# A change to a kernel

A Trainium2 kernel in raw Bass. Each change is traced through the code before it is run; then its result is given, and at the end why.

## The inputs

From the reference program:

~~~python
D_MODEL = 1024
BATCH = 1
SEQ = 256
DEPTH = 1
DEC_BATCH = 8
DEC_SEQ = 4
PAST_LEN = 2048
PAGE_SIZE = 128
HEAD_DIM = 64
N_ATT_HEADS = 12
ATT_WIDTH = N_ATT_HEADS * HEAD_DIM
CONV_GROUPS = 4
CONV_WIDTH = D_MODEL - ATT_WIDTH
CONV_K = 3
DILATION_PATTERNS = ((128, 1), (512, 4), (2048, 16))
WINDOW_MAX = max(w for w, _ in DILATION_PATTERNS)
Q_BLOCK = 128
ROPE_THETA = 10000.0
N_EXPERTS = 32
TOP_K = 4
D_FF = D_MODEL
SWIGLU_ALPHA = 1.702
SWIGLU_LIMIT = 7.0
MOE_BLOCK = 128
NORM_EPS = 1e-6
NEG_INF = -1e30
IN_PROJ_WIDTH = 3 * ATT_WIDTH + 3 * CONV_WIDTH
IN_SPLITS = (ATT_WIDTH, 2 * ATT_WIDTH, 3 * ATT_WIDTH,
             3 * ATT_WIDTH + CONV_WIDTH, 3 * ATT_WIDTH + 2 * CONV_WIDTH)
kernel_name = 'hybrid_dilated_attn_shortconv_moe_step'
_drawn_inputs = setup_inputs
def setup_inputs(seed: int = 0) -> dict:
    key = jax.random.key(seed)
    ks = jax.random.split(key, 32)
    f32 = jnp.float32
    wbuf = min(WINDOW_MAX, PAST_LEN)
    def nrm(k, shape, scale=1.0):
        return jax.random.normal(k, shape, f32) * scale
    L = DEPTH
    return {
        'x_prompt': nrm(ks[0], (BATCH, SEQ, D_MODEL)),
        'x_sample': nrm(ks[1], (DEC_BATCH, DEC_SEQ, D_MODEL)),
        'cache_k': nrm(ks[2], (L, DEC_BATCH, wbuf, N_ATT_HEADS, HEAD_DIM)),
        'cache_v': nrm(ks[3], (L, DEC_BATCH, wbuf, N_ATT_HEADS, HEAD_DIM)),
        'state_conv': nrm(ks[4], (L, DEC_BATCH, CONV_K - 1, CONV_WIDTH)),
        'c_prompt': nrm(ks[5], (BATCH, D_MODEL)),
        'c_sample': nrm(ks[6], (DEC_BATCH, D_MODEL)),
        'w_ada': nrm(ks[7], (L, D_MODEL, 6 * D_MODEL), D_MODEL ** -0.5),
        'b_ada': nrm(ks[8], (L, 6 * D_MODEL), 0.02),
        'g_norm_mix': 1.0 + nrm(ks[9], (L, D_MODEL), 0.02),
        'w_in': nrm(ks[10], (L, D_MODEL, IN_PROJ_WIDTH), D_MODEL ** -0.5),
        'conv_w': nrm(ks[11], (L, CONV_K, CONV_WIDTH), CONV_K ** -0.5),
        'g_attn_out': 1.0 + nrm(ks[12], (L, ATT_WIDTH), 0.02),
        'g_conv_out': 1.0 + nrm(ks[13], (L, CONV_WIDTH), 0.02),
        'w_out': nrm(ks[14], (L, D_MODEL, D_MODEL), D_MODEL ** -0.5),
        'g_norm_ffn': 1.0 + nrm(ks[15], (L, D_MODEL), 0.02),
        'w_router': nrm(ks[16], (L, D_MODEL, N_EXPERTS), D_MODEL ** -0.5),
        'b_router': nrm(ks[17], (L, N_EXPERTS), 0.01),
        'w_gate': nrm(ks[18], (L, N_EXPERTS, D_MODEL, D_FF), D_MODEL ** -0.5),
        'b_gate': nrm(ks[19], (L, N_EXPERTS, D_FF), 0.01),
        'w_up': nrm(ks[20], (L, N_EXPERTS, D_MODEL, D_FF), D_MODEL ** -0.5),
        'b_up': nrm(ks[21], (L, N_EXPERTS, D_FF), 0.01),
        'w_down': nrm(ks[22], (L, N_EXPERTS, D_FF, D_MODEL), D_FF ** -0.5),
        'b_down': nrm(ks[23], (L, N_EXPERTS, D_MODEL), 0.01),
        'g_final': 1.0 + nrm(ks[24], (D_MODEL,), 0.02),
    }
def setup_inputs(seed=0):
    import zlib
    import numpy as np
    out = dict(_drawn_inputs(seed))
    spreads = {}
    factors = {'g_conv_out': 3.043,
     'b_router': 4.713,
     'b_gate': 21.771,
     'b_up': 27.427,
     'b_down': 25.168,
     'g_final': 8.153,
     'g_attn_out': 3.022}
    for name, (base, spread) in spreads.items():
        noise = np.random.default_rng([zlib.crc32(name.encode()), seed]).standard_normal(out[name].shape)
        drawn = base * np.exp(spread * noise) if base else spread * noise
        out[name] = __import__('jax').numpy.asarray(drawn.astype(out[name].dtype))
    for name, factor in factors.items():
        out[name] = (out[name] * factor).astype(out[name].dtype)
    return out
~~~

## The kernel

This version passes the check below. Parts that the changes do not touch are left out, as marked.

~~~python
import math
from contextlib import ExitStack
import concourse.bass as bass
from concourse import mybir
F32 = mybir.dt.float32
I32 = mybir.dt.int32
U32 = mybir.dt.uint32
ALU = mybir.AluOpType
ACT = mybir.ActivationFunctionType
AX = mybir.AxisListType
ds = bass.ds
P = 128
# ... lines 13 to 18 left out
NT = SEQ + NSAMP
# ... lines 20 to 27 left out
NEXP = 32
TOPK = 4
# ... lines 30 to 52 left out
TOK_TILES = ((0, 128), (128, 128), (256, 32))
ROWS = 32
STAGES = 4
XTRA = STAGES * PIECE
SOLO = 3
TURNS = NEXP + 1 + SOLO
PAIR = 2
NB = PAIR * TURNS
# ... lines 61 to 71 left out
MOVED = -10000.0
def program(nc, x_prompt, x_sample, cache_k, cache_v, state_conv, c_prompt, c_sample,
# ... lines 74 to 78 left out
    with ctx:
        def sb(name, shape, dt=F32):
            return ctx.enter_context(nc.sbuf_tensor(name, shape, dt))
        def sem(name):
            return ctx.enter_context(nc.semaphore(name))
# ... lines 84 to 137 left out
        GT = view(o, NT); o += NT
        gsT = view(o, NT); o += NT
        tri = view(o, P); o += P
        iota = view(o, NT); o += NT
# ... lines 142 to 144 left out
        idxf = view(o, 3, TOPK); o += 3 * TOPK
        gates = view(o, 3, TOPK); o += 3 * TOPK
        gsum = view(o, 4); o += 4
        sel = view(o, 3, NEXP); o += 3 * NEXP
# ... lines 149 to 153 left out
        heavy_row = view(o, TURNS); o += TURNS
        sg0 = view(o, 256); o += 256
        assert o <= o_s - XTRA, (o, o_s)
        c_part, c_cnt, c_more, c_one, c_off, c_heavy, c_light, c_first, c_end, c_free, c_rows, c_key, c_rank, c_others, c_rest = (
            col[:, i:i + 1] for i in range(15))
        o = o_s
        eq4 = view(o, 3 * TOPK * NEXP); o += 3 * TOPK * NEXP
        G = view(o, 3, NEXP); o += 3 * NEXP
        gs = view(o, 3, NEXP); o += 3 * NEXP
        hotg = [view(o_s + NT * i, NT) for i in range(PAIR)]
        assert o_s + PAIR * NT <= o
        place = view(o, 3, NB); o += 3 * NB
        gate_of = view(o, 3, NB); o += 3 * NB
        own_b = view(o, ROWS); o += ROWS
        hot = view(o, 3, PAIR * ROWS); o += 3 * PAIR * ROWS
        top_rows = view(o, PAIR * GW); o += PAIR * GW
        posm = view(o, 3, NEXP); o += 3 * NEXP
        own2 = view(o, NB); o += NB
        own = view(o, TURNS); o += TURNS
        own1 = view(o, TURNS); o += TURNS
        starts = view(o, TURNS); o += TURNS
        less = view(o, NB); o += NB
        order = view(o, TURNS); o += TURNS
        ahead = view(o, NEXP); o += NEXP
        top3 = view(o, SOLO); o += SOLO
        top_more = view(o, SOLO); o += SOLO
        x_top = view(o, SOLO); o += SOLO
        c_from = [view(o + i, 1) for i in range(SOLO)]; o += SOLO
        c_sum = view(o, 1); o += 1
        odds = view(o, SOLO); o += SOLO
        c_open = view(o, 1); o += 1
        jump = view(o, 24); o += 24
# ... lines 186 to 190 left out
        xrows = [top_rows[:, GW * i:GW * (i + 1)] for i in range(PAIR)]
        tok_of = [x[:, GW - 3:GW - 2] for x in xrows]
        gate_col = [xrows[i][:, GW - 2 + i:GW - 1 + i] for i in range(PAIR)]
        ident = sb("ident", [P, P])
        ones = sb("ones", [P, P])
# ... lines 196 to 214 left out
        ps = ctx.enter_context(nc.psum_tensor("ps", [P, 8, 512], F32))
# ... lines 216 to 218 left out
        piece_in = [sem(f"piece_in{s}") for s in range(SLOTS)]
        pieces_used = sem("pieces_used")
        pe_passed = sem("pe_passed")
        in_rows = sem("in_rows")
        in_x = sem("in_x")
        in_tab = sem("in_tab")
        in_moe = sem("in_moe")
        mods_copied, mods_T, mods_ready = (sem(n) for n in (
            "mods_copied", "mods_T", "mods_ready"))
        s_max = sem("s_max")
        piece_used = [sem(f"piece_used{i}") for i in range(PAIR)]
        logits_T, logits_copied = sem("logits_T"), sem("logits_copied")
        sqrt_loaded = sem("sqrt_loaded")
        k_in = [sem(f"k_in{c}") for c in range(CHUNKS)]
        v_in = sem("v_in")
        k_used = sem("k_used")
        v_used = sem("v_used")
        out_kv = sem("out_kv")
        out_end = sem("out_end")
        dve_step = sem("dve_step")
        (vec_T, vec_copied, x_T, x_copied, silu, c_T, c_copied, c_sig,
# ... lines 240 to 244 left out
         logits_made, h2_T, h2_copied, selected, places_made, gates_T,
         gates_less_max, gates_exp, x2_ready, y_copied, z_made, z_copied,
         bcu_made, bcu_copied, k_stored, conv_stored) = (sem(n) for n in (
# ... lines 248 to 253 left out
            "logits_made", "h2_T", "h2_copied", "selected", "places_made", "gates_T",
            "gates_less_max", "gates_exp", "x2_ready", "y_copied", "z_made", "z_copied",
            "bcu_made", "bcu_copied", "k_stored", "conv_stored"))
        kt_copied_a, kt_copied_d = sem("kt_copied_a"), sem("kt_copied_d")
        st_made, qb_zero, qb_made, qb_ready, s_made, s_masked, s_neg, s_exp, s_recip = (sem(n) for n in (
            "st_made", "qb_zero", "qb_made", "qb_ready", "s_made", "s_masked", "s_neg", "s_exp", "s_recip"))
        pt_made, pt_copied, o_scaled, o_T, o_copied = (sem(n) for n in (
            "pt_made", "pt_copied", "o_scaled", "o_T", "o_copied"))
        hot_ready, x_made, x_copied_rows, xT_made, xe_ready = (sem(n) for n in (
            "hot_ready", "x_made", "x_copied_rows", "xT_made", "xe_ready"))
        g_clipped, g_sig, u_clipped, glu, act_ready, act_T, actT_ready, ye_ready = (sem(n) for n in (
            "g_clipped", "g_sig", "u_clipped", "glu", "act_ready", "act_T", "actT_ready", "ye_ready"))
        hotg_ready, comb_made, acc_added = (sem(n) for n in (
            "hotg_ready", "comb_made", "acc_added"))
        consts_made, over_ready, ranks_made, starts_ready, heavy_made, free_ready, order_made, own_ready = (sem(n) for n in (
            "consts_made", "over_ready", "ranks_made", "starts_ready", "heavy_made", "free_ready", "order_made", "own_ready"))
        gs_ready, gsT_made, gsT_ready = sem("gs_ready"), sem("gsT_made"), sem("gsT_ready")
        places_T, blk_made, blk_ready = (sem(n) for n in (
# ... lines 272 to 277 stand in the diff
        wait_passed = pe_passed
        counts = {}
        def step(ins, signal, by=1):
            ins.then_inc(signal, by)
            counts[signal.name] = counts.get(signal.name, 0) + by
            return counts[signal.name]
# ... lines 284 to 291 left out
        def units(b):
            return (1,) if isinstance(b, int) and b < 2 * SOLO and b % 2 else (0, 1)
        def before(b):
            return sum(len(units(c)) for c in range(b)) if isinstance(b, int) else 2 * b - SOLO
        def stream(b):
            return sum(units(c) == (0, 1) for c in range(b)) if isinstance(b, int) else b - SOLO
        def pair_turn(n):
            return [b for b in range(TURNS) if len(units(b)) == 2][n] if isinstance(n, int) else n + SOLO
        STREAMS = stream(TURNS)
        def done(b, i):
            return before(b) + units(b).index(i) + 1
        stage_at = [SLOTS * PIECE + TABS + o_s - XTRA + HALF * i for i in range(8)] + [SLOTS * PIECE + HALF * i for i in range(2)]
        def buffer(p):
            return mem[:, stage_at[HOME[p]]:stage_at[HOME[p]] + HALF]
        def landed(p, n):
            mine = loads(p)
            return 16 * len(mine) * n + (16 * (mine.index(p) + 1) + 16 * len(range(HOME[p], FRONT_PIECES, SLOTS)))
        acc_h = acc.rearrange("p (q h) n -> p q h n", h=2)
        def bank_pair(b, w):
            return ps[:, b:b + 2, :].rearrange("p b c -> p (b c)")[:, 0:w]
        @block.sync
        def _(sp):
            for row, src in ((0, b_ada), (48, g_norm_mix), (56, g_norm_ffn), (64, g_final),
                             (72, g_attn_out), (78, g_conv_out), (80, conv_w)):
                flat = src if len(src.shape) == 1 else src.rearrange(
# ... lines 317 to 323 left out
            sp.dma_start(ident[:, :], c_ident).then_inc(in_rows, 16)
# ... lines 325 to 394 left out
            for n in range(SOLO):
                expert(n)
            with sp.Fori(SOLO, STREAMS) as n:
                expert(n)
        @block.gpsimd
        def _(pool):
# ... lines 401 to 415 left out
            for dst, src in ((brow[0:NEXP, :], b_gate[0]), (brow[NEXP:2 * NEXP, :], b_up[0]),
# ... lines 417 to 419 left out
                             (brrow[0:1, :], b_router), (iota, c_iota), (tri, c_tri)):
# ... lines 421 to 440 left out
            pool.dma_start(fin_row, g_final.rearrange("(o d) -> o d", o=1).to_broadcast([P, D])).then_inc(fin_in, 16)
# ... lines 442 to 451 left out
        def _(te):
            tr = te.transpose
            def take_wait():
                te.sem_inc(pe_passed, 1)
            def mm(out, a, b, first, last):
                return te.matmul(out, a, b, start=first, stop=last)
# ... lines 458 to 593 left out
            def keys_T(s, c):
# ... lines 595 to 603 left out
                for hp in range(PAIRS):
                    last = tr(ps[:, b + hp // 4, (hp % 4) * P:(hp % 4 + 1) * P], K[:, c, hp * P:(hp + 1) * P], ident[:, :])
                last.then_inc(k_used, 1)
            def scores_of(out, keys):
                for o in range(2):
                    for j in range(SETS):
                        half, jp = divmod(j, 2)
                        last = mm(out(j), qb[:, 2 * j + o, :], keys(3 * half + jp + o), o == 0, o == 1)
# ... lines 612 to 630 left out
            def probs_T(s):
# ... lines 632 to 635 left out
                for c in range(CHUNKS):
                    tr(ps[:, 4 + 3 * (c // 4), (c % 4) * P:(c % 4 + 1) * P], sP[:, c * P:(c + 1) * P], ident[:, :])
                tr(ps[0:NSAMP, 7, 384:512], sP[:, KEYS:KEYS + NSAMP], ident[:, :]).then_inc(pt_made, 1)
            def values(s):
# ... lines 640 to 643 left out
                for c in range(CHUNKS):
                    for j in range(SETS):
                        mm(ps[32 * j:32 * j + 32, 4, 0:w], PT[:, c, 32 * j:32 * j + 32],
                           V[:, c, w * j:w * j + w], c == 0, False)
                for j in range(SETS):
                    last = mm(ps[32 * j:32 * j + 32, 4, 0:w], PT[0:NSAMP, CHUNKS, 32 * j:32 * j + 32],
                              Z[0:NSAMP, 2, 2 * ATT + w * j:2 * ATT + w * j + w], False, True)
                last.then_inc(v_used, 1)
            def outputs_T(s):
                te.wait_ge(o_scaled, s + 1)
                take_wait()
                for i in range(HPS):
                    for a in range(2):
                        last = mm(ps[a * HD:(a + 1) * HD, 7, i * P:(i + 1) * P], o_sb[:, i * HD:(i + 1) * HD],
                                  ident[:, :], True, True)
# ... lines 659 to 685 left out
            for c in range(KD):
# ... lines 687 to 692 left out
                for k in range(KD):
                    if c == 0:
                        te.wait_ge(cat_ready, k + 1)
                    last = mm(ps[:, b, 0:NT], w[:, k, (c % 2) * P:(c % 2 + 1) * P], hT[:, k, :], k == 0, k == KD - 1)
                last.then_inc(pieces_used if c % 2 else mix_made, 1)
            te.wait_ge(in_moe, 16 * 9)
            step(mm(ps[:, 0, 0:1], tri[:, :], ones[:, 0:1], True, True), consts_made)
            sumsq(scratch, range(KD), 1, x1_ss, x1_sq)
            for k in range(KD):
                te.wait_ge(h2_ready, k + 1)
                last = mm(ps[0:NEXP, 2, 0:NT], wr[:, k, :], hT[:, k, :], k == 0, k == KD - 1)
            step(last, logits_T)
            te.wait_ge(logits_copied, 1)
            for t, (t0, tn) in enumerate(TOK_TILES):
                mm(ps[0:tn, 2, t * 32:(t + 1) * 32], GT[0:NEXP, t0:t0 + tn], ident[0:NEXP, 0:NEXP], True, False)
                last = mm(ps[0:tn, 2, t * 32:(t + 1) * 32], ones[0:1, 0:tn], brrow[0:1, :], False, True)
            step(last, logits_made)
            for t, (t0, tn) in enumerate(TOK_TILES):
                for j in range(2):
                    b = 3 + (2 * t + j) % 4
                    if t == 2:
                        te.wait_ge(h2_copied, j + 1)
                    for k in range(4):
                        last = tr(ps[0:tn, b, k * P:(k + 1) * P], hT[:, 4 * j + k, t0:t0 + tn], ident[:, :])
# ... lines 717 to 729 stand in the diff
            te.wait_ge(over_ready, 3)
# ... lines 731 to 745 stand in the diff
            te.wait_ge(gates_T, 1)
            te.wait_ge(gsT_ready, 1)
            for t, (t0, tn) in enumerate(TOK_TILES):
                mm(ps[0:tn, 5, NB * t:NB * (t + 1)], gsT[0:NEXP, t0:t0 + tn], own2[0:NEXP, :], True, False)
# ... lines 750 to 756 stand in the diff
                if (not isinstance(b, int) or b > 0) and i in units(b - 1):
                    te.wait_ge(u_clipped, done(b - 1, i))
                for t in range(3):
                    for q in range(4):
                        last = mm(ps[q * 32:(q + 1) * 32, 2 + i, 0:GW], hot[:, t, i * ROWS:(i + 1) * ROWS], h2tok[:, t, q, :],
                                  t == 0, t == 2)
                last.then_inc(x_made, 1)
            def gather_T(b, i):
                te.wait_ge(x_copied_rows, done(b, i))
                for c in range(2):
                    last = tr(ps[:, 2 + i, c * P:(c + 1) * P], xrows[i][:, c * P:(c + 1) * P], ident[:, :])
                last.then_inc(xT_made, 1)
            def piece(b, j, i, x, bank):
                n = stream(b)
                q1 = j % 4
                for c in range(2):
# ... lines 773 to 780 left out
                    for q in range(4):
                        last = mm(ps[32 * q:32 * q + 32, bank + i, 0:256], x[i][:, c * P + 32 * q1:c * P + 32 * q1 + 32],
# ... lines 783 to 789 left out
            def biases(b):
                for q in range(4):
                    for i in units(b):
                        for u in range(2):
                            r = slice((2 * i + u) * NEXP, (2 * i + u + 1) * NEXP)
                            mm(ps[32 * q:32 * q + 32, 2 * u + i, 0:256], own_b[r, :], brow[r, q * 256:(q + 1) * 256], True, False)
            def act_rows_T(b, i):
# ... lines 797 to 799 left out
                for c in range(2):
                    last = tr(ps[:, 4 + i, c * P:(c + 1) * P], tu[i][:, c * P:(c + 1) * P], ident[:, :])
                last.then_inc(act_T, 1)
            def combine(b, h):
# ... lines 804 to 807 left out
                for i in units(b):
                    for q in range(4):
                        last = mm(ps[:, 4 + q, 0:NT], ye[i][32 * q:32 * q + 32, h * P:(h + 1) * P], hotg[i][32 * q:32 * q + 32, :],
                                  i == units(b)[0], i == 1)
                last.then_inc(comb_made, 1)
            def bias_sums(h):
                if h > 0:
                    te.wait_ge(acc_added, h)
                for q in range(4):
                    k = 2 * q + h
                    last = mm(ps[:, 4 + q, 0:NT], bdown[0:NEXP, k * P:(k + 1) * P], GT[0:NEXP, :], True, True)
# ... lines 819 to 823 left out
            def turn(b, last=False):
# ... lines 825 to 828 left out
                for u, pieces in enumerate((GATE, UP)):
# ... lines 830 to 846 left out
            for b in range(2 * SOLO + 1):
                turn(b)
            with te.Fori(2 * SOLO + 1, TURNS - 1) as b:
                turn(b)
            turn(TURNS - 1, last=True)
            combine(TURNS - 1, 0)
            combine(TURNS - 1, 1)
            for t, (t0, tn) in enumerate(TOK_TILES):
                for k in range(KD):
                    te.wait_ge(x2_ready, k + 1)
                    last = tr(ps[0:tn, 2 * t + k // 4, (k % 4) * P:(k % 4 + 1) * P], xT[:, k, t0:t0 + tn], ident[:, :])
                step(last, x2_T)
        @block.vector
        def _(ve):
            def go(ins, signal=dve_step):
                ve.wait_ge(signal, step(ins, signal))
            def TT(out, a, b, op):
                return ve.tensor_tensor(out, a, b, op)
            go(ve.memset(ones[:, :], 1.0))
# ... lines 866 to 872 left out
            go(TT(crow[0:9, :], crow[0:9, :], csig[0:9, :], ALU.mult), silu)
# ... lines 874 to 940 left out
            go(TT(hT[:, KA:KD, :], hT[:, KA:KD, :], BCU[:, 0:2, :], ALU.mult), conv_done)
            blocks = ((0, 128), (128, 256))
            def p_mask(h):
# ... lines 944 to 948 left out
                for i, (c0, cn) in enumerate(blocks):
                    go(ve.tensor_reduce(stat[:, 4 * (h % 3) + i:4 * (h % 3) + i + 1], b[:, c0:c0 + cn], AX.X, ALU.max,
                                        negate=True), p_max)
            def p_norm(h):
# ... lines 953 to 955 left out
                for i, (c0, cn) in enumerate(blocks):
# ... lines 957 to 981 left out
            def v_mask_recent(s):
# ... lines 983 to 987 left out
                ve.tensor_reduce(stat[:, 12:13], sP[:, 0:512], AX.X, ALU.max, negate=True).then_inc(s_max, 1)
            def v_mask(s):
# ... lines 990 to 995 left out
                ve.tensor_reduce(stat[:, 13:14], sP[:, 512:KEYS + NSAMP], AX.X, ALU.max, negate=True).then_inc(s_max, 1)
                ve.wait_ge(s_max, 2 * s + 2)
                TT(stat[:, 8:9], stat[:, 12:13], stat[:, 13:14], ALU.min).then_inc(s_neg, 1)
# ... lines 999 to 1039 left out
            def residual(k, src, f, name):
# ... lines 1041 to 1043 left out
                go(TT(t.rearrange("p (s t) -> p s t", t=TS), src[:, SEQ:NT].rearrange("p (s t) -> p s t", t=TS),
                      mods[:, f + k, 1:9].unsqueeze(2).to_broadcast([P, NSEQ, TS]), ALU.mult))
                go(TT(xT[:, k, SEQ:NT], xT[:, k, SEQ:NT], t, ALU.add), name)
# ... lines 1047 to 1052 left out
                residual(k, ps[:, 2 + k % 6, 0:NT], 16, x1_ready)
            ve.wait_ge(consts_made, 1)
            go(ve.tensor_copy(c_part, ps[:, 0, 0:1]))
            for t, (t0, tn) in enumerate(TOK_TILES):
# ... lines 1057 to 1072 stand in the diff
                scaled = step(ve.scalar_tensor_tensor(hT[:, k, 0:SEQ], xT[:, k, 0:SEQ], gs2[:, k, 0:1], rstd2[:, 0:SEQ],
                                                      ALU.mult, ALU.mult), dve_step)
                if k:
                    ve.wait_ge(dve_step, scaled - 1)
                    step(ve.tensor_scalar(hT[:, k - 1, 0:SEQ], hT[:, k - 1, 0:SEQ], mods[:, 24 + k - 1, 0:1], None,
                                          ALU.add), h2_ready)
            ve.wait_ge(dve_step, scaled)
            go(ve.tensor_scalar(hT[:, KD - 1, 0:SEQ], hT[:, KD - 1, 0:SEQ], mods[:, 24 + KD - 1, 0:1], None, ALU.add), h2_ready)
            go(ve.memset(idxf, -1.0))
            go(ve.memset(gates, 0.0))
# ... lines 1083 to 1088 stand in the diff
                    n = step(op(t, tn), signal)
                ve.wait_ge(signal, n)
            tiles(lambda t, tn: ve.tensor_copy(logit[0:tn, t, :], ps[0:tn, 2, t * 32:(t + 1) * 32]))
            tiles(lambda t, tn: ve.max(top8[0:tn, t, :], logit[0:tn, t, :]))
            tiles(lambda t, tn: ve.tensor_scalar(gates[0:tn, t, :], top8[0:tn, t, 0:TOPK], top8[0:tn, t, 0:1], None,
# ... lines 1094 to 1114 stand in the diff
            go(ve.tensor_scalar(c_others[0:NEXP, :], c_rank[0:NEXP, :], float(SOLO), c_more[0:NEXP, :], ALU.is_ge, ALU.mult))
            go(ve.tensor_scalar(top_more[0:NEXP, :], iota[0:NEXP, 0:SOLO], c_rank[0:NEXP, :], c_more[0:NEXP, :],
# ... lines 1117 to 1127 stand in the diff
            for i in range(SOLO):
                if i > 0:
                    go(TT(c_sum[0:NEXP, :], c_from[i - 1][0:NEXP, :], x_top[0:NEXP, i:i + 1], ALU.add))
                    at = c_sum[0:NEXP, :]
                go(ve.scalar_tensor_tensor(jumps[0:NEXP, :], iota[0:NEXP, 0:24], at, jump[0:NEXP, :], ALU.is_lt, ALU.mult))
                go(ve.tensor_reduce(c_from[i][0:NEXP, :], jumps[0:NEXP, :], AX.X, ALU.add))
            go(ve.scalar_tensor_tensor(c_first[0:NEXP, :], ps[0:NEXP, 2, 0:1], c_from[2][0:NEXP, :], c_rest[0:NEXP, :], ALU.add, ALU.mult))
            for i in range(1, SOLO):
                go(ve.scalar_tensor_tensor(c_first[0:NEXP, :], top3[0:NEXP, i:i + 1], c_from[i - 1][0:NEXP, :], c_first[0:NEXP, :],
                                           ALU.mult, ALU.add))
            go(ve.scalar_tensor_tensor(c_heavy[0:NEXP, :], c_one[0:NEXP, :], 500.0, c_first[0:NEXP, :], ALU.mult, ALU.add))
# ... lines 1139 to 1144 stand in the diff
            go(ve.scalar_tensor_tensor(own2[0:NEXP, TURNS:NB], iota[0:NEXP, 0:TURNS], c_end[0:NEXP, :], own1[0:NEXP, :],
                                       ALU.is_lt, ALU.mult), own_ready)
            go(ve.tensor_scalar(c_rows[0:NEXP, :], c_first[0:NEXP, :], float(ROWS), None, ALU.mult))
            ve.wait_ge(order_made, 1)
            go(ve.scalar_tensor_tensor(own2[0:NEXP, 0:TURNS], ps[0:NEXP, 3, 0:TURNS], c_light[0:NEXP, :], starts[0:NEXP, :],
                                       ALU.is_equal, ALU.add), own_ready)
            ve.wait_ge(blk_made, 1)
            go(ve.tensor_copy(exp_row[0:1, :].bitcast(I32), ps[0:1, 0, 0:TURNS]), blk_ready)
            go(ve.tensor_copy(heavy_row[0:1, :].bitcast(I32), ps[0:1, 0, 64:64 + TURNS]), blk_ready)
# ... lines 1154 to 1161 stand in the diff
                                  ps[0:tn, 5, 256 + NB * t:256 + NB * (t + 1)].rearrange("p (o t) -> p o t", o=PAIR)))
            def add_up(b, h):
                ve.wait_ge(comb_made, 2 * b + 3 + h)
                ve.wait_ge(acc_added, 2 * b + 1 + h)
                TT(acc_h[:, :, h, :], acc_h[:, :, h, :], ps[:, 4:8, 0:NT], ALU.add).then_inc(acc_added, 1)
            def one_hot(b):
                at = place[:, :, PAIR * b:PAIR * (b + 1)] if isinstance(b, int) else place[:, :, ds(b * PAIR, PAIR)]
                TT(hot.rearrange("p t (o r) -> p t o r", o=PAIR),
                   iota[:, 0:ROWS].unsqueeze(1).unsqueeze(1).to_broadcast([P, 3, PAIR, ROWS]),
                   at.unsqueeze(3).to_broadcast([P, 3, PAIR, ROWS]), ALU.is_equal).then_inc(hot_ready, 1)
                at = gate_of[:, :, PAIR * b:PAIR * (b + 1)] if isinstance(b, int) else gate_of[:, :, ds(b * PAIR, PAIR)]
                ve.tensor_copy(h2tok[:, :, :, GW - 2:GW], at.unsqueeze(2).to_broadcast([P, 3, 4, PAIR])).then_inc(hot_ready, 1)
            def gated_rows(b):
                ve.wait_ge(x_copied_rows, before(b) + len(units(b)))
                ve.wait_ge(comb_made, 2 * b + 2)
                for i in units(b):
                    ve.tensor_scalar(hotg[i], iota, tok_of[i], gate_col[i], ALU.is_equal, ALU.mult).then_inc(hotg_ready, 1)
            def spread(b):
                at = own[:, b:b + 1] if isinstance(b, int) else own[:, ds(b, 1)]
                ve.tensor_copy(own_b, at.to_broadcast([P, ROWS])).then_inc(own_spread, 1)
            def total(b, h, first=False):
# ... lines 1183 to 1185 left out
                else:
                    ve.wait_ge(acc_added, 2 * b + (h - 1))
                    TT(acc_h[:, :, h, :], acc_h[:, :, h, :], ps[:, 4:8, 0:NT], ALU.add).then_inc(acc_added, 1)
            def turn(b, last=False):
# ... lines 1190 to 1196 left out
                for i in units(b):
                    ve.wait_ge(g_sig, done(b, i))
                    TT(sg[i], sg[i], tg[i], ALU.mult).then_inc(glu, 1)
# ... lines 1200 to 1215 left out
            for b in range(2 * SOLO + 1):
                turn(b)
            with ve.Fori(2 * SOLO + 1, TURNS - 1) as b:
                turn(b)
            turn(TURNS - 1, last=True)
            for h in range(2):
                total(TURNS, h)
            ve.wait_ge(acc_added, 2 * TURNS + 2)
            go(TT(samp(acc), samp(acc), per_seq(mods[:, 40:48, 1:9]), ALU.mult))
            go(TT(samp(xT), samp(xT), samp(acc), ALU.add))
# ... lines 1226 to 1229 left out
            for t, (t0, tn) in enumerate(TOK_TILES):
# ... lines 1231 to 1235 left out
        def _(se):
            def go(ins, signal):
                se.wait_ge(signal, step(ins, signal))
            def copy(out, in_, signal):
                return step(se.copy(out, in_), signal)
            se.wait_ge(in_rows, 16 * 11)
            go(se.activation(csig[0:9, :], crow[0:9, :], ACT.Sigmoid), c_sig)
            for k in range(KD):
                se.wait_ge(x_T, k + 1)
                copy(xT[:, k, :], ps[:, (k + 1) % 8, 0:NT], x_copied)
            se.wait_ge(x_copied, KD)
            def squares(src, name, ready=None, order=range(0, KD, 2)):
                for k in order:
# ... lines 1249 to 1260 left out
            def copy_mods(b, i, made):
# ... lines 1262 to 1264 left out
                copy(mod_rows, ps[:, b, :], mods_copied)
            copy_mods(0, 0, KD)
            for c in range(9):
                for t, (t0, tn) in enumerate(TOK_TILES):
# ... lines 1269 to 1273 left out
                    if t < 2:
                        copy(Z[:, t, c * 256:(c + 1) * 256], ps[:, b, 0:256], z_copied)
                    else:
                        for j in range(4):
                            copy(Z[0:tn, t, c * 256 + 64 * j:c * 256 + 64 * j + 64], ps[32 * j:32 * j + 32, b, 0:64], z_copied)
            for j in range(6):
# ... lines 1280 to 1283 left out
                copy(BCU[:, j, :], ps[:, 1 + j, 0:NT], bcu_copied)
            se.wait_ge(k_stored, 16 * 2)
            for hp in range(PAIRS):
# ... lines 1287 to 1289 left out
                copy(dst, ps[:, b, :].rearrange("p (i t c) -> p i t c", i=2, t=2), qk_copied)
            se.wait_ge(conv_rows_T, 1)
            copy(COT[0:NCS, :], ps[0:NCS, 0, 0:CONV], conv_rows)
            blocks = ((0, 128), (128, 256))
            def p_exp(h):
                b = pP[h % 3]
                se.wait_ge(p_max, 2 * (h) + 2)
                for i, (c0, cn) in enumerate(blocks):
# ... lines 1298 to 1300 left out
            def p_out(h):
                hp, a = h // 2, HD * (h % 2)
                se.wait_ge(p_out_made, h + 1)
                copy(hT[a:a + HD, hp, 0:SEQ], ps[a:a + HD, 5 + h % 2, 0:SEQ], p_out_copied)
            p_exp(0)
            for h in range(HEADS):
# ... lines 1307 to 1309 left out
                copy(pPT[h % 2], ps[:, 3 + h % 2, 0:384], p_T_copied)
# ... lines 1311 to 1313 left out
            def a_q_blocks(s):
# ... lines 1315 to 1320 left out
                se.copy(qb[:, :, 0:QR], src.rearrange("p (g r) -> p g r", r=QR)).then_inc(qb_ready, 1)
            def a_keys(s, c):
                se.wait_ge(k_used, CHUNKS * s + c + 1)
                b = 2 * (c % 2)
                if c < 2:
                    se.copy(KT[c % 2], bank_pair(b, ATT).rearrange("p (h n) -> p h n", n=P)).then_inc(kt_copied_a, 1)
                else:
                    se.copy(KT[c % 2][:, 4:6, :], ps[:, b + 1, 0:256].rearrange("p (h n) -> p h n", h=2)) \
# ... lines 1329 to 1332 left out
            def a_probs(s):
                se.wait_ge(pt_made, s + 1)
                se.copy(PT[:, 0:4, :], ps[:, 4, :].rearrange("p (c n) -> p c n", n=P)).then_inc(pt_copied, 1)
                se.copy(PT[:, 4:CHUNKS, :], ps[:, 7, 0:384].rearrange("p (c n) -> p c n", n=P)).then_inc(pt_copied, 1)
                se.copy(PT[0:NSAMP, CHUNKS, :], ps[0:NSAMP, 7, 384:512]).then_inc(pt_copied, 1)
# ... lines 1338 to 1361 left out
            squares(hT, cat_sq, order=(6, 0, 2, 4))
# ... lines 1363 to 1367 left out
            copy(GT[0:NEXP, :], ps[0:NEXP, 2, 0:NT], logits_copied)
            for t, (t0, tn) in enumerate(TOK_TILES):
                se.wait_ge(gates_less_max, t + 1)
                step(se.activation(gates[0:tn, t, :], gates[0:tn, t, :], ACT.Exp, accum_out=gsum[0:tn, t:t + 1]), gates_exp)
            se.wait_ge(moe_zeros, 1)
            for i in range(6):
                t, j = i // 2, i % 2
# ... lines 1375 to 1381 stand in the diff
            def where_to(n):
                t = pair_turn(n)
                at = heavy_row[0:1, t:t + 1] if isinstance(t, int) else heavy_row[0:1, ds(t, 1)]
                return se.value_load(at.bitcast(I32), min_val=0, max_val=1)
            def hold(heavy, n, j):
# ... lines 1387 to 1392 left out
                se.copy(mem[:, slot:slot + HALF], mem[:, ds(heavy * (stage_at[HOME[2 * j + 1]] - slot) + slot, HALF)]).then_inc(held_in[1], 1)
            def copy_rows(b, i):
# ... lines 1395 to 1397 left out
                se.copy(xrows[i], ps[:, 2 + i, 0:GW]).then_inc(x_copied_rows, 1)
            def copy_x(b, i):
                se.wait_ge(xT_made, done(b, i))
                se.copy(xe[i], ps[:, 2 + i, 0:256]).then_inc(xe_ready, 1)
            def turn(b, last=False):
# ... lines 1403 to 1422 left out
                for i in units(b):
                    se.wait_ge(act_T, done(b, i))
                    se.copy(actT[i], ps[:, 4 + i, 0:256]).then_inc(actT_ready, 1)
# ... lines 1426 to 1430 left out
                for i in units(b):
                    se.wait_ge(piece_used[i], HALVES * ((b if i else n) + 1))
                    se.copy(ye[i], ps[:, 4 + i, 0:256]).then_inc(ye_ready, 1)
# ... lines 1434 to 1438 left out
            for b in range(2 * SOLO + 1):
                turn(b)
            with se.Fori(2 * SOLO + 1, TURNS - 1) as b:
                turn(b)
            turn(TURNS - 1, last=True)
            load_sqrt()
            for t, (t0, tn) in enumerate(TOK_TILES):
# ... lines 1446 to 1453 left out
def constants():
# ... lines 1455 to 1458 left out
    out = {"c_ident": np.eye(P, dtype=np.float32),
           "c_tri": np.triu(np.ones((P, P), np.float32), 1),
# ... lines 1461 to 1483 left out
def kernel(**inputs):
# ... lines 1485 to 1493 left out
    for i, shape in enumerate(_OUTS):
# ... lines 1495 to 1498 left out
~~~

## The check

Each version is built for the chip and then run in the instruction-level simulator with its race detector on. The run must end, and the outputs must be finite and agree with the reference within bounds. A version can fail by a data race, a semaphore race, a deadlock, NaN or inf, wrong values, a read of memory that it has not written, or a refusal by the build. The simulator fills memory that was never written with NaN and refuses most reads of bytes that still belong to an earlier tile.

## Change 1, to the kernel above

~~~diff
--- before.py
+++ after.py
@@ -272,6 +272,7 @@
             "places_T", "blk_made", "blk_ready"))
         x2_T, fin_in = (sem(n) for n in (
             "x2_T", "fin_in"))
+        gates_made, posm_copied = sem("gates_made"), sem("posm_copied")
         y_sq, y_std = sem("y_sq"), sem("y_std")
         moe_zeros, own_spread = sem("moe_zeros"), sem("own_spread")
         held_in = [sem(f"held_in{i}") for i in range(2)]
@@ -717,13 +718,12 @@
                     step(last, h2_T)
             te.wait_ge(selected, 1)
             for t, (t0, tn) in enumerate(TOK_TILES):
+                last = mm(ps[0:NEXP, 0, 96:97], sel[0:tn, t, :], ones[0:tn, 0:1], t == 0, t == 2)
+            step(last, places_made)
+            for t, (t0, tn) in enumerate(TOK_TILES):
                 for u in range(t):
                     mm(ps[0:tn, 7, t * 32:(t + 1) * 32], ones[:, 0:tn], sel[:, u, :], u == 0, False)
-                mm(ps[0:tn, 7, t * 32:(t + 1) * 32], tri[0:tn, 0:tn], sel[0:tn, t, :], t == 0, True)
-            for t, (t0, tn) in enumerate(TOK_TILES):
-                mm(ps[0:NEXP, 7, 96:97], sel[0:tn, t, :], ones[0:tn, 0:1], t == 0, t == 2)
-            for t, (t0, tn) in enumerate(TOK_TILES):
-                last = tr(ps[0:NEXP, 1, t0:t0 + tn], G[0:tn, t, :], ident[0:tn, 0:tn])
+                last = mm(ps[0:tn, 7, t * 32:(t + 1) * 32], tri[0:tn, 0:tn], sel[0:tn, t, :], t == 0, True)
             step(last, places_made)
             te.wait_ge(over_ready, 2)
             step(mm(ps[0:NEXP, 2, 64:64 + NEXP], c_key[0:NEXP, :].to_broadcast([NEXP, NEXP]), ident[0:NEXP, 0:NEXP], True, True), ranks_made)
@@ -731,15 +731,19 @@
             mm(ps[0:NEXP, 2, 0:1], tri[0:NEXP, 0:NEXP], c_others[0:NEXP, :], True, True)
             mm(ps[0:NEXP, 2, 2:2 + SOLO], ones[0:NEXP, 0:NEXP], top_more[0:NEXP, :], True, True)
             step(mm(ps[0:NEXP, 2, 1:2], tri[0:NEXP, 0:NEXP], c_one[0:NEXP, :], True, True), ranks_made)
+            te.wait_ge(selected, 2)
+            for t, (t0, tn) in enumerate(TOK_TILES):
+                last = tr(ps[0:NEXP, 1, t0:t0 + tn], G[0:tn, t, :], ident[0:tn, 0:tn])
+            step(last, gates_made)
+            te.wait_ge(starts_ready, 1)
+            step(mm(ps[0:TURNS, 6, 0:1], starts[0:NEXP, :], ones[0:NEXP, 0:1], True, True), heavy_made)
+            te.wait_ge(free_ready, 1)
+            step(mm(ps[0:NEXP, 3, 0:TURNS], c_free[0:TURNS, :].to_broadcast([TURNS, NEXP]), order[0:TURNS, :], True, True), order_made)
             te.wait_ge(gs_ready, 1)
             te.wait_ge(h2_copied, 6)
             for t, (t0, tn) in enumerate(TOK_TILES):
                 last = tr(ps[0:NEXP, 4, t0:t0 + tn], gs[0:tn, t, :], ident[0:tn, 0:tn])
             step(last, gsT_made)
-            te.wait_ge(starts_ready, 1)
-            step(mm(ps[0:TURNS, 6, 0:1], starts[0:NEXP, :], ones[0:NEXP, 0:1], True, True), heavy_made)
-            te.wait_ge(free_ready, 1)
-            step(mm(ps[0:NEXP, 3, 0:TURNS], c_free[0:TURNS, :].to_broadcast([TURNS, NEXP]), order[0:TURNS, :], True, True), order_made)
             te.wait_ge(own_ready, 2)
             mm(ps[0:1, 0, 0:TURNS], c_part[0:NEXP, :], own2[0:NEXP, 0:TURNS], True, True)
             step(mm(ps[0:1, 0, 64:64 + TURNS], ones[0:NEXP, 0:1], starts[0:NEXP, :], True, True), blk_made)
@@ -750,7 +754,7 @@
                 mm(ps[0:tn, 5, NB * t + TURNS:NB * (t + 1)], c_rows[0:NEXP, :].to_broadcast([NEXP, tn]), own2[0:NEXP, TURNS:NB],
                    False, True)
                 last = mm(ps[0:tn, 5, 256 + NB * t:256 + NB * (t + 1)], GT[0:NEXP, t0:t0 + tn], own2[0:NEXP, :], True, True)
-            step(last, places_T)
+                step(last, places_T)
             def gather(b, i):
                 if i == units(b)[0]:
                     te.wait_ge(hot_ready, 2 * b + 2)
@@ -1057,16 +1061,6 @@
                 go(ve.tensor_scalar(h2tok[0:tn, t, :, GW - 3:GW - 2], c_part[0:tn, :].unsqueeze(1).to_broadcast([tn, 4, 1]),
                                     float(t0), None, ALU.add))
             recip(rstd2, x1_std)
-            go(ve.tensor_scalar(less[:, TURNS:NB], iota[:, 0:TURNS], float(ROWS), float(ROWS + 1), ALU.mult, ALU.add))
-            go(ve.memset(less[:, 0:TURNS], 1.0))
-            go(ve.tensor_scalar(odds, iota[:, 0:SOLO], 2.0, 1.0, ALU.mult, ALU.add))
-            go(ve.memset(jump, 1.0))
-            go(ve.memset(jump[:, 0:2 * SOLO:2], 2.0))
-            go(ve.memset(jump[:, 1:2 * SOLO:2], 0.0))
-            go(ve.tensor_scalar(top3, odds, c_part, None, ALU.is_equal))
-            go(ve.tensor_reduce(c_open, top3, AX.X, ALU.add))
-            go(ve.tensor_scalar(c_open, c_open, -1.0, 1.0, ALU.mult, ALU.add))
-            go(ve.scalar_tensor_tensor(order[0:TURNS, :], ident[0:TURNS, 0:TURNS], -1000.0, tri[0:TURNS, 0:TURNS], ALU.mult, ALU.add))
             go(TT(hT[:, :, SEQ:NT], xT[:, :, SEQ:NT], rstd2[:, SEQ:NT].unsqueeze(1).to_broadcast([P, KD, NSAMP]), ALU.mult))
             modulate_samples(gs2, 24, dve_step)
             for k in range(KD):
@@ -1083,6 +1077,16 @@
             go(ve.memset(posm, 0.0))
             go(ve.memset(place, -1.0))
             go(ve.memset(gate_of, 0.0))
+            go(ve.tensor_scalar(less[:, TURNS:NB], iota[:, 0:TURNS], float(ROWS), float(ROWS + 1), ALU.mult, ALU.add))
+            go(ve.memset(less[:, 0:TURNS], 1.0))
+            go(ve.tensor_scalar(odds, iota[:, 0:SOLO], 2.0, 1.0, ALU.mult, ALU.add))
+            go(ve.memset(jump, 1.0))
+            go(ve.memset(jump[:, 0:2 * SOLO:2], 2.0))
+            go(ve.memset(jump[:, 1:2 * SOLO:2], 0.0))
+            go(ve.tensor_scalar(top3, odds, c_part, None, ALU.is_equal))
+            go(ve.tensor_reduce(c_open, top3, AX.X, ALU.add))
+            go(ve.tensor_scalar(c_open, c_open, -1.0, 1.0, ALU.mult, ALU.add))
+            go(ve.scalar_tensor_tensor(order[0:TURNS, :], ident[0:TURNS, 0:TURNS], -1000.0, tri[0:TURNS, 0:TURNS], ALU.mult, ALU.add))
             ve.wait_ge(logits_made, 1)
             def tiles(op, signal=dve_step):
                 for t, (t0, tn) in enumerate(TOK_TILES):
@@ -1094,21 +1098,20 @@
                                                  ALU.subtract), gates_less_max)
             tiles(lambda t, tn: ve.max_index(idx8[0:tn, t, :].bitcast(U32), top8[0:tn, t, :], logit[0:tn, t, :]))
             tiles(lambda t, tn: ve.tensor_copy(idxf[0:tn, t, :], idx8[0:tn, t, 0:TOPK].bitcast(U32)))
+            e4 = eq4.rearrange("p (t j e) -> p t j e", t=3, j=TOPK)
+            ie = iota[:, 0:NEXP].unsqueeze(1).unsqueeze(1).to_broadcast([P, 3, TOPK, NEXP])
+            go(TT(e4, ie, idxf.unsqueeze(3).to_broadcast([P, 3, TOPK, NEXP]), ALU.is_equal))
+            go(ve.tensor_reduce(sel, e4.rearrange("p t j e -> p t e j"), AX.X, ALU.add), selected)
             ve.wait_ge(gates_exp, 3)
             tiles(lambda t, tn: ve.reciprocal(gsum[0:tn, t:t + 1], gsum[0:tn, t:t + 1]))
             tiles(lambda t, tn: ve.tensor_scalar(gates[0:tn, t, :], gates[0:tn, t, :], gsum[0:tn, t:t + 1], None, ALU.mult))
-            e4 = eq4.rearrange("p (t j e) -> p t j e", t=3, j=TOPK)
-            ie = iota[:, 0:NEXP].unsqueeze(1).unsqueeze(1).to_broadcast([P, 3, TOPK, NEXP])
-            go(TT(e4, ie, idxf.unsqueeze(3).to_broadcast([P, 3, TOPK, NEXP]), ALU.is_equal))
-            go(ve.tensor_reduce(sel, e4.rearrange("p t j e -> p t e j"), AX.X, ALU.add))
-            go(TT(e4, e4, gates.unsqueeze(3).to_broadcast([P, 3, TOPK, NEXP]), ALU.mult))
-            go(ve.tensor_reduce(G, e4.rearrange("p t j e -> p t e j"), AX.X, ALU.add), selected)
             ve.wait_ge(places_made, 1)
-            go(ve.tensor_copy(c_cnt[0:NEXP, :], ps[0:NEXP, 7, 96:97]))
+            go(ve.tensor_copy(c_cnt[0:NEXP, :], ps[0:NEXP, 0, 96:97]))
             go(ve.tensor_scalar(over[0:NEXP, :], iota[0:NEXP, 1:9], float(ROWS), c_cnt[0:NEXP, :], ALU.mult, ALU.is_lt))
             go(ve.tensor_reduce(c_more[0:NEXP, :], over[0:NEXP, :], AX.X, ALU.add))
             go(ve.scalar_tensor_tensor(c_key[0:NEXP, :], c_more[0:NEXP, :], float(NEXP), c_part[0:NEXP, :], ALU.mult, ALU.subtract), over_ready)
             go(ve.tensor_scalar(c_one[0:NEXP, :], c_more[0:NEXP, :], 0.0, None, ALU.is_equal), over_ready)
+            go(TT(e4, e4, gates.unsqueeze(3).to_broadcast([P, 3, TOPK, NEXP]), ALU.mult))
             ve.wait_ge(ranks_made, 1)
             go(ve.tensor_scalar(ahead[0:NEXP, :], ps[0:NEXP, 2, 64:64 + NEXP], c_key[0:NEXP, :], None, ALU.is_gt))
             go(ve.tensor_reduce(c_rank[0:NEXP, :], ahead[0:NEXP, :], AX.X, ALU.add))
@@ -1117,11 +1120,8 @@
                                 ALU.is_equal, ALU.mult), over_ready)
             go(ve.tensor_scalar(top3[0:NEXP, :], iota[0:NEXP, 0:SOLO], c_rank[0:NEXP, :], None, ALU.is_equal))
             go(ve.tensor_scalar(c_rest[0:NEXP, :], c_rank[0:NEXP, :], float(SOLO), None, ALU.is_ge))
-            for t, (t0, tn) in enumerate(TOK_TILES):
-                go(ve.tensor_copy(posm[0:tn, t, :], ps[0:tn, 7, t * 32:(t + 1) * 32]))
             go(ve.tensor_scalar(c_off[0:NEXP, :], c_one[0:NEXP, :], -500.0, -500.0, ALU.mult, ALU.add))
-            go(ve.scalar_tensor_tensor(gs, posm, 1.0 - MOVED, sel, ALU.add, ALU.mult))
-            go(ve.tensor_scalar(gs, gs, MOVED, None, ALU.add), gs_ready)
+            go(ve.tensor_reduce(G, e4.rearrange("p t j e -> p t e j"), AX.X, ALU.add), selected)
             ve.wait_ge(ranks_made, 2)
             go(ve.tensor_copy(x_top[0:NEXP, :], ps[0:NEXP, 2, 2:2 + SOLO]))
             at = x_top[0:NEXP, 0:1]
@@ -1139,6 +1139,9 @@
             go(ve.tensor_scalar(starts[0:NEXP, :], iota[0:NEXP, 0:TURNS], c_heavy[0:NEXP, :], None, ALU.is_equal), starts_ready)
             go(TT(c_end[0:NEXP, :], c_first[0:NEXP, :], c_more[0:NEXP, :], ALU.add))
             go(ve.tensor_scalar(own1[0:NEXP, :], iota[0:NEXP, 0:TURNS], c_first[0:NEXP, :], None, ALU.is_ge))
+            ve.wait_ge(posm_copied, 3)
+            go(ve.scalar_tensor_tensor(gs, posm, 1.0 - MOVED, sel, ALU.add, ALU.mult))
+            go(ve.tensor_scalar(gs, gs, MOVED, None, ALU.add), gs_ready)
             go(TT(c_light[0:NEXP, :], c_off[0:NEXP, :], ps[0:NEXP, 2, 1:2], ALU.add))
             ve.wait_ge(heavy_made, 1)
             go(ve.tensor_scalar(c_free[0:TURNS, :], ps[0:TURNS, 6, 0:1], -1.0, c_open[0:TURNS, :], ALU.mult, ALU.add), free_ready)
@@ -1154,8 +1157,8 @@
             for i in range(PAIR):
                 for u in range(2):
                     go(ve.tensor_copy(own[(2 * i + u) * NEXP:(2 * i + u + 1) * NEXP, :], own2[0:NEXP, TURNS * i:TURNS * (i + 1)]))
-            ve.wait_ge(places_T, 1)
             for t, (t0, tn) in enumerate(TOK_TILES):
+                ve.wait_ge(places_T, t + 1)
                 go(TT(place[0:tn, t, :].rearrange("p (t o) -> p o t", o=PAIR), ps[0:tn, 5, NB * t:NB * (t + 1)].rearrange(
                     "p (o t) -> p o t", o=PAIR), less[0:tn, :].rearrange("p (o t) -> p o t", o=PAIR), ALU.subtract))
                 go(ve.tensor_copy(gate_of[0:tn, t, :].rearrange("p (t o) -> p o t", o=PAIR),
@@ -1375,7 +1378,10 @@
                 tn = TOK_TILES[t][1]
                 se.wait_ge(h2_T, i + 1)
                 copy(h2tok[0:tn, t, 2 * j:2 * j + 2, 0:256], ps[0:tn, 3 + i % 4, :].rearrange("p (q c) -> p q c", q=2), h2_copied)
-            se.wait_ge(places_made, 1)
+            se.wait_ge(places_made, 2)
+            for t, (t0, tn) in enumerate(TOK_TILES):
+                copy(posm[0:tn, t, :], ps[0:tn, 7, t * 32:(t + 1) * 32], posm_copied)
+            se.wait_ge(gates_made, 1)
             copy(GT[0:NEXP, :], ps[0:NEXP, 1, 0:NT], gates_T)
             se.wait_ge(gsT_made, 1)
             copy(gsT[0:NEXP, :], ps[0:NEXP, 4, 0:NT], gsT_ready)
~~~

### Trace

1. The hunks, in order.
   - Hunk 1: new semaphores `gates_made` and `posm_copied`.
   - Hunk 2 (PE): the expert counts go to `ps[0:NEXP, 0, 96:97]` (bank 0 instead of bank 7) with their own `places_made` step. The place sums in bank 7 give a second step. The G transposes leave this spot.
   - Hunk 3 (PE): adds `te.wait_ge(selected, 2)`, the G transposes into bank 1 and `gates_made`. The `heavy_made` (bank 6) and `order_made` (bank 3) matmuls move above `gs_ready` and `h2_copied, 6`.
   - Hunk 4 (PE): `step(last, places_T)` moves inside the tile loop over bank 5.
   - Hunks 5 and 6 (DVE): setup of `less`, `odds`, `jump`, `top3`, `c_open` and `order` moves later.
   - Hunk 7 (DVE): `sel` signals `selected` before the gates are normalised; `c_cnt` reads bank 0; the e4 product comes after `over_ready`.
   - Hunk 8 (DVE): the posm copies go, and the G reduce gives the second `selected`.
   - Hunk 9 (DVE): gs follows `posm_copied, 3`.
   - Hunk 10 (DVE): waits `places_T, t + 1` per tile.
   - Hunk 11 (ACT): waits `places_made, 2`, copies posm three times, then waits `gates_made`.

2. Hunk 2, bank 0. The earlier use of bank 0 in sight is `step(mm(ps[:, 0, 0:1], ...), consts_made)`, read by DVE with `go(ve.tensor_copy(c_part, ps[:, 0, 0:1]))`. The new matmul waits `selected` 1, which DVE raises long after that read. DVE reads the count after `places_made` 1, while PE goes on into bank 7, another bank. The next write into bank 0 in sight, `ps[0:1, 0, 0:TURNS]`, waits `own_ready` 2, which follows the read. The three count matmuls form one group with start at t=0 and stop at t=2, over 128, 128 and 32 rows. The body of `sumsq` is left out, so its banks are unknown.

3. Hunk 7, `sel` and e4. `sel` is reduced from e4 with `go`, which waits on its own completion. The in-place product by `gates` therefore cannot overtake that read. `gates` is finished first: `gates_exp` 3 and two `tiles` calls, each ending in a wait. The G reduce again ends in `go`, as the second `selected`. PE's reads of `sel` come after count 1 and its reads of G after count 2. Only these two calls raise `selected`, so each count has one meaning.

4. Hunks 5 and 6, setup. First readers: `jump` at `jumps`, `top3` rewritten after `c_rank`, `c_open` at `c_free`, `order` at the bank 3 matmul after `free_ready`, `less` at `place`. All come after the new spot on DVE's program, each setup op ending in a self-wait. `jumps` is named in a left-out line. Nothing is read before it is written here.

5. Hunk 11 and hunk 9, posm. `go(ve.memset(posm, 0.0))` precedes `selected` 1, which precedes `places_made` 2, so ACT's copies are ordered after the memset. Rows 32 to 127 of tile 2 keep zero. ACT writes posm three times, `posm_copied` reaches 3, and DVE's wait is met only by the whole set. ScalarE may read PSUM and write SBUF, so the operands are legal.

6. Could the new waits deadlock? PE gives `places_made` 2 without needing ACT. DVE's path to `starts_ready` needs `ranks_made` 1 and 2; PE's need `over_ready` 2 and 3, both given before the G reduce. PE's `selected` 2 is given before DVE waits `ranks_made` 2, and PE stepped that already. PE then waits `starts_ready`, gives `heavy_made`, and waits `free_ready`. DVE waits `posm_copied` 3, gives `gs_ready`, waits `heavy_made`, gives `free_ready`. No cycle.

7. Hunk 3: is bank 6 free when `mm(ps[0:TURNS, 6, 0:1], ...)` runs? The h2 transposes use bank `3 + (2 * t + j) % 4`: for i = 0 to 5, banks 3, 4, 5, 6, 3, 4. ACT copies them with `copy(h2tok[...], ps[0:tn, 3 + i % 4, :]...)`; i = 3 reads bank 6, partitions 0 to 127, column 0 included. PE's early waits are `if t == 2: te.wait_ge(h2_copied, j + 1)`, that is counts 1 and 2, covering i = 0 and 1 only. Copy i = 3 makes count 4. The old order had `te.wait_ge(h2_copied, 6)` before the bank 6 matmul; now it stands after.

8. Could another chain cover it? PE now waits `selected` 2 and `starts_ready` 1, both from DVE. DVE's waits up to `starts` are `logits_made`, `gates_exp` 3, `places_made` 1 and `ranks_made` 1 and 2. Only `gates_exp` comes from ACT, and ACT issues those Exp activations before the six h2 copies. `posm_copied` would follow the copies, but DVE waits on it after `starts_ready`. So nothing orders PE's write of `ps[0:36, 6, 0:1]` after ACT's read of the same words. The long DVE chain makes an actual overlap unlikely in time, but the order is not enforced.

9. Bank 3, `order_made`: it waits `free_ready`, which follows DVE's wait for `posm_copied` 3, and ACT issues those copies after all six h2 copies. The Trainium skill's PSUM page calls the ScalarE queue strict FIFO, so bank 3 is better covered than bank 6.

10. Hunk 4 and hunk 10: what does PE do after the first `places_T`? Trips: t=0 writes bank 5 columns 0 to 71 and 256 to 327 (NB = 2·36 = 72) and steps to 1. With no wait, t=1 writes columns 72 to 143 and 328 to 399, again bank 5, partitions 0 to 127; t=2 writes columns 144 to 215 and 400 to 471, partitions 0 to 31. DVE, released at count 1, runs `go(TT(place[0:tn, t, :]..., ps[0:tn, 5, ...]` and then the `gate_of` copy, both reading bank 5 in all four quadrants.

11. Do disjoint columns help? The Trainium skill's PSUM page says a TensorE write and a VectorE read of one bank and quadrant collide even at disjoint columns, with wrong read data, and that guarding must go by bank. At t=0 the DVE read has nothing holding it apart from PE's t=1 and t=2 matmuls. PE's next three matmuls are already in its queue when count 1 arrives, so overlap is plausible, depending on when DVE reaches the wait after its `own` copies. The old single `places_T` after t=2 kept the bank quiet.

12. Bank 1: the G transposes wait `selected` 2, ACT reads after `gates_made`. Bank 7: ACT reads after `places_made` 2, and DVE's `gs_ready` and PE's later waits follow `posm_copied`. Neither adds a fault in the printed lines.

13. Weighing. Two orderings were removed: the `h2_copied, 6` guard ahead of the bank 6 write, and the whole-bank guard before DVE reads bank 5. The bank 6 pair comes first in the program and touches the same words; the bank 5 pair is a bank conflict. Both are unordered accesses to PSUM. Values, memory and waits otherwise hold, so the race detector is expected to report a data race.

Verdict before the run: it fails with a data race (chance of passing: 8 in 100).

### Result

The version failed with a data race.

~~~text
PsumBankConflict: PSUM bank conflict (core 0): PE WRITE(ps) and the earlier Activation READ(ps) both use PSUM bank 6, partitions 0-31, and nothing orders them: the earlier instruction is Activation instruction #248 and engine PE is only synchronized with Activation instructions through #246.
Prior Instruction I-7418 : ACT TensorCopy wait:S[h2_T]>=4 out=[dt.float32@mem_set+28434:[[46848, 128], [259, 2], [1, 256]]] in=[dt.float32@ps_set+3072:[[4096, 128], [1, 512]]]  update:S[h2_copied]++1
Current Instruction I-3388 :  PE Matmult wait:S[starts_ready]>=1 out=[dt.float32@ps_set+3072:[[4096, 36], [1, 1]]] in=[dt.float32@ones_set:[[128, 32], [1, 1]], dt.float32@mem_set+46534:[[46848, 32], [1, 36]]] start_tensor_calc=True stop_tensor_calc=True tile_size=(32, 64) tile_position=(0, 0)  update:S[heavy_made]++1
~~~

## Trying a fix

Step 7 found this: PE's `heavy_made` write is I-3388, ACT's bank 6 copy is #248 (`h2_T` 4), and #246 is copy two. The count-6 wait must precede that write. Steps 10 and 11 show the same slip in bank 5; one `places_T` after all tiles mends it.

~~~diff
--- before.py
+++ after.py
@@ -736,4 +736,5 @@
                 last = tr(ps[0:NEXP, 1, t0:t0 + tn], G[0:tn, t, :], ident[0:tn, 0:tn])
             step(last, gates_made)
+            te.wait_ge(h2_copied, 6)
             te.wait_ge(starts_ready, 1)
             step(mm(ps[0:TURNS, 6, 0:1], starts[0:NEXP, :], ones[0:NEXP, 0:1], True, True), heavy_made)
@@ -741,5 +742,4 @@
             step(mm(ps[0:NEXP, 3, 0:TURNS], c_free[0:TURNS, :].to_broadcast([TURNS, NEXP]), order[0:TURNS, :], True, True), order_made)
             te.wait_ge(gs_ready, 1)
-            te.wait_ge(h2_copied, 6)
             for t, (t0, tn) in enumerate(TOK_TILES):
                 last = tr(ps[0:NEXP, 4, t0:t0 + tn], gs[0:tn, t, :], ident[0:tn, 0:tn])
@@ -755,5 +755,5 @@
                    False, True)
                 last = mm(ps[0:tn, 5, 256 + NB * t:256 + NB * (t + 1)], GT[0:NEXP, t0:t0 + tn], own2[0:NEXP, :], True, True)
-                step(last, places_T)
+            step(last, places_T)
             def gather(b, i):
                 if i == units(b)[0]:
@@ -1158,6 +1158,6 @@
                 for u in range(2):
                     go(ve.tensor_copy(own[(2 * i + u) * NEXP:(2 * i + u + 1) * NEXP, :], own2[0:NEXP, TURNS * i:TURNS * (i + 1)]))
+            ve.wait_ge(places_T, 1)
             for t, (t0, tn) in enumerate(TOK_TILES):
-                ve.wait_ge(places_T, t + 1)
                 go(TT(place[0:tn, t, :].rearrange("p (t o) -> p o t", o=PAIR), ps[0:tn, 5, NB * t:NB * (t + 1)].rearrange(
                     "p (o t) -> p o t", o=PAIR), less[0:tn, :].rearrange("p (o t) -> p o t", o=PAIR), ALU.subtract))
~~~

Count 6 puts all six ACT copies before the PE writes to banks 6, 3 and 4. PE has already given every `h2_T` step, so the earlier wait should close no cycle. The single `places_T` ends all bank 5 writes before DVE reads them, and both sides again use count 1. The remaining risk is a conflict in banks 0, 1 or 7 through left-out lines such as `sumsq`; the printed orderings there look sound. Chance of passing: 88 in 100.

The patched version passed the check.

The patched version passed, so the run bears out both guards together; bank 5 was not tested alone, and it was not run on a chip. The patch cures bank 6. The cause's "count-6 wait must precede that write" is too strong: count 4 covers that read, and 6 also covers banks 3 and 4. It gives up per-tile `places_T` and its overlap; one bank per tile could keep it. The forecast's `sumsq` risk guessed at left-out lines.

## Why change 1 failed

The rule that decides is the message's own: two engines' accesses to one PSUM bank and quadrant (here bank 6, partitions 0-31) must be ordered. The Trainium skill's PSUM page agrees, per bank and quadrant. Before the change, `te.wait_ge(h2_copied, 6)` stood ahead of the `heavy_made` matmul and protected it.

On a chip an overlap would raise `PSUM_COLLISION` and corrupt the read; nothing in the failing version enforces the order, though the long DVE chain makes an overlap unlikely (not run).

The trace in hindsight. The forecast before the first run was right, and steps 7 and 8 decided it. Step 6 is false in "without needing ACT": before `places_made`, PE waits `h2_copied` 1 and 2, which ACT gives. Step 4 is false on first readers: `top3` is first read by `tensor_reduce(c_open, top3, ...)` and `c_open` by its in-place `tensor_scalar`, both inside the moved block. Neither changes the finding. Step 2 left `sumsq` open and step 4 the left-out `jumps`; the patched version's pass is consistent with both. The bank 5 race of steps 10 and 11 was never reported: the failing run stopped at bank 6, and the patched version no longer has it.

To carry over. When a PSUM write is moved up past a wait, list which earlier readers of that bank the wait covered, by count, and check that each is still ordered before the write, by a wait that reaches its count or by a chain through other semaphores, as `posm_copied` and `free_ready` give for bank 3.
